# Hybrid layer mixing retention, gated delta-net and MoBA attention heads

A Trainium2 kernel in raw Bass, and a series of changes to it. Each change is traced through the code, then its result is given.

The kernel projects a 256-token input through streamed weight tiles, mixes eight pairs of heads and projects the result back. The tensor engine runs the projection as a list of units, 64 per group, in the four `pj` PSUM banks, and the mixing matmuls of the previous pair go between those units in the four `mx` banks. Each compute engine walks the same unit numbers with its own `advance` or `stream`, so that splitting weights into high and low parts, evacuating `pj` into `raw` and the mixing steps interleave by the offsets in `U_GDN`, `U_RET` and `U_MOBA`. Pair p is mixed from unit 128 * (p + 1), while groups 2p + 2 and 2p + 3 are projected. Named semaphores with counts per pair, head or level order the engines, and nothing else does.

## The inputs

The reference program's inputs, by name, type and shape:

~~~text
x: float32 [1, 256, 2048]
norm_w: float32 [1, 2048]
w_in: float32 [1, 2048, 8204]
conv_w: float32 [1, 4, 2304]
a_log: float32 [1, 6]
dt_bias: float32 [1, 6]
ret_norm_w: float32 [1, 4, 128]
gdn_norm_w: float32 [1, 128]
q_norm_w: float32 [1, 128]
k_norm_w: float32 [1, 128]
w_out: float32 [1, 2048, 2048]
~~~

## The kernel

This version passes the check below. Parts that the changes do not touch are left out, as marked.

~~~python
from contextlib import ExitStack
import numpy as np
import concourse.bass as bass
from concourse import mybir
F32 = mybir.dt.float32
F32R = mybir.dt.float32r
ALU = mybir.AluOpType
ACT = mybir.ActivationFunctionType
AX = mybir.AxisListType
P = 128
D = 2048
T = 256
C = T // P
KC = D // P
RET, GDN, MOBA = 4, 6, 6
RET_COL = 0
GDN_COL = 4 * RET * P
AB_COL = GDN_COL + 4 * GDN * P
MOBA_COL = AB_COL + 2 * GDN
AB = 2 * GDN
EPS = 1e-6
SCALE = float(P) ** -0.5
CONV = 4
PAD = CONV - 1
TK = 2
TPH = KC // TK
UPT = 4 * TK
HEADS = RET + GDN + MOBA
GROUPS = HEADS + D // 512
NRAW, NSPLIT, LEAD = 8, 4, 3
TILES = GROUPS * TPH
PAIRS = [("gdn", 0), ("gdn", 1), ("gdn", 2), ("ret", 0), ("ret", 1), ("moba", 0), ("moba", 1), ("moba", 2)]
Y_BLOCK = {"ret": 0, "gdn": RET, "moba": RET + GDN}
VEC_LO = (1, 3, 5, 7)
LOW_AT = 4
LEVELS = 7
HALF = P // 2
K_ID, K_UP, K_ONE = 0, P, 2 * P
K_POW = 3 * P
K_FIRST = K_POW + 8
K_LEVEL = K_FIRST
K_DECAY = K_LEVEL + (LEVELS - 1) * P
K_DIST = K_DECAY + RET * P
K_FIRST_T = K_DIST + 3 * P
K_STACK = K_FIRST_T + HALF
K_KDEC = K_STACK + HALF
K_QDEC = K_KDEC + RET
K_COLS = K_QDEC + RET
R_NORM = 0
R_CONV = R_NORM + KC
R_RET = R_CONV + CONV * 3 * GDN
R_GDN = R_RET + RET
R_Q = R_GDN + 1
R_K = R_Q + 1
R_ROWS = R_K + 1
U_GDN = {"gram": 15, "vtok": 22, "t5": 73}
for _l in range(1, LEVELS):
    U_GDN[f"x{_l}"] = 22 + 9 * _l
    U_GDN[f"y{_l}"] = 25 + 9 * _l
U_GDN.update(x6=77, y6=80, v0=84, s1=89, ks=93, v1=98, o=103)
U_FIRST = 90
U_TAIL = 12
U_RET = {"gram": 18, "s1": 24, "qs": 30, "o": 30, "tr": 46}
U_MOBA = {"nrm": 8, "bc": 16, "score": 22, "pt": 40, "o": 48}
def constants():
    t = np.zeros((P, K_COLS), np.float64)
    p, c = np.arange(P)[:, None], np.arange(P)[None, :]
    t[:, K_ID:K_ID + P] = p == c
    t[:, K_UP:K_UP + P] = p <= c
    t[:, K_ONE:K_ONE + P] = 1
    for l in range(1, LEVELS):
        b = 2 ** l
        t[:, K_LEVEL + (l - 1) * P:K_LEVEL + l * P] = ((p // b) % 2 == 1) & (c // b == p // b - 1)
    for h in range(RET):
        lg = np.log1p(-2.0 ** (-5.0 - h))
        t[:, K_DECAY + h * P:K_DECAY + (h + 1) * P] = np.where(c >= p, np.exp(np.maximum(c - p, 0) * lg), 0) * SCALE
        t[:, K_KDEC + h] = np.exp((P - 1 - np.arange(P)) * lg) * SCALE
        t[:, K_QDEC + h] = np.exp((np.arange(P) + 1) * lg)
    c2 = np.arange(HALF)[None, :]
    t[:, K_FIRST_T:K_FIRST_T + HALF] = np.where((c2 % 2 == 1) & (p % HALF == c2 - 1), -1, 0)
    t[:, K_STACK:K_STACK + HALF] = p % HALF == c2
    s = np.arange(2 * P)[None, :]
    t[:, K_DIST:K_DIST + P] = np.where(c <= p, c - p, -1e30)
    t[:, K_DIST + P:K_DIST + 3 * P] = np.where(s <= p + P, s - p - P, -1e30)
    t[:, K_POW:K_POW + 8] = -0.5
    return t.astype(np.float32)
def layer(nc, x, norm_w, w_in, conv_w, a_log, dt_bias, ret_norm_w, gdn_norm_w, q_norm_w, k_norm_w, w_out,
          table, out):
    ctx = ExitStack()
    with ctx:
        def sb(name, shape, dt=F32):
            return ctx.enter_context(nc.sbuf_tensor(name, shape, dt))
        sems = {}
        def S(name):
            if name not in sems:
                sems[name] = ctx.enter_context(nc.semaphore(name))
            return sems[name]
# ... lines 98 to 137 left out
        pj = [ctx.enter_context(nc.psum_tensor(f"pj{s}", [P, 512], F32)) for s in range(4)]
        mx = [ctx.enter_context(nc.psum_tensor(f"mx{s}", [P, 512], F32)) for s in range(4)]
# ... lines 140 to 147 left out
        def h_tmp(k, n=1):
            buf = (cv, th)[k // 2 % 6 // 3]
            at = k // 2 % 3 * 512 + k % 2 * T
            return buf[:, at:at + n * T]
        def four(ap):
            return ap.rearrange("p (n c) -> p n c", c=P)
        def stacked(bank):
            return bank[:, 0:4 * HALF].rearrange("p (n c) -> p n c", n=4)
        A_G, A_BETA, A_GC, A_NGC, A_EGC, A_NEGC, A_GL, A_Z, A_E, A_U, A_L, A_T1, A_T2, A_T3, A_ELAST, A_TB = range(16)
        def chunk_in(h, s, c):
            return raw[:, h, s, PAD + c * P:PAD + (c + 1) * P]
        def lo_count(n, vec):
            v = n // TPH * len(VEC_LO) + sum(q < n % TPH for q in VEC_LO)
            return v if vec else n - v
# ... lines 162 to 166 left out
        def wait_used(eng, n):
# ... lines 168 to 172 left out
            else:
                eng.wait_ge(S("out_psum"), 2 * (g + 1 - HEADS))
        def evacuated(v):
            head, rest = divmod(v + 6, 64)
            return (head - 1, rest // 2) if 0 < head <= HEADS and rest < 8 and rest % 2 == 0 else None
        def low_part(eng, n, name):
            eng.wait_ge(S("hi_done"), n + 1)
            eng.tensor_tensor(w_lo[:, n % NSPLIT, :], w_raw[:, n % NRAW, :],
                              w_hi[:, n % NSPLIT, :].bitcast(F32), ALU.subtract).then_inc(S(name), 1)
# ... lines 182 to 236 left out
        def _(act):
# ... lines 238 to 243 left out
            def evacuate_low(g, s):
                act.wait_ge(S("proj_done"), 4 * g + s + 1)
                act.activation(ev_lo[:, s, :], pj[s][:, T:2 * T], ACT.Copy).then_inc(S("ev_lo_done"), 1)
# ... lines 247 to 252 left out
            def advance(u):
                for v in range(pos[0], min(u, 64 * GROUPS)):
                    if evacuated(v):
                        evacuate_low(*evacuated(v))
                    if v % UPT == 0 and v // UPT + LEAD < TILES:
                        high_part(v // UPT + LEAD)
                    if v > 64 * HEADS and v % 64 == 0:
                        send(2 * (v // 64 - HEADS) - 2)
                        send(2 * (v // 64 - HEADS) - 1)
                pos[0] = max(pos[0], u)
# ... lines 263 to 301 left out
            def split_y(p, y0):
                act.wait_ge(S("yf_done"), p + 1)
                act.activation(yT[:, y0:y0 + 2, 0, :], yf[:, :, :], ACT.Copy).then_inc(S("y_hi"), 1)
            def tail(p):
                if p and PAIRS[p - 1][0] == "gdn":
                    split_y(p - 1, Y_BLOCK["gdn"] + 2 * PAIRS[p - 1][1])
            def decay_exp(j):
                act.wait_ge(S("clip_done"), 4 * (j + 1))
                act.activation(ee[:, :, :], dd[:, :, :], ACT.Exp).then_inc(S("exp_decay"), 1)
            def tanh_first(j):
                act.wait_ge(S("conv_v"), 2 * j + 1)
                th3, cv3 = (b[:, :].rearrange("p (h s t) -> p h s t", h=2, s=3) for b in (th, cv))
                act.activation(th3[:, 0], cv3[:, 0], ACT.Tanh, scale=0.5).then_inc(S("tanh_kq"), 1)
            def mix_gdn(p, j, base):
                U = {k: base + v for k, v in U_GDN.items()}
# ... lines 317 to 332 left out
                advance(U["vtok"])
                act.wait_ge(S("vtok"), j + 1)
                act.wait_ge(S("g_scalars"), j + 1)
                for n in range(4):
                    act.activation(vr[:, n, :], mx[2][:, n * P:(n + 1) * P], ACT.Copy,
                                   scale=sm[:, 40 + n:41 + n]).then_inc(S("vr"), 1)
                def widen(dst, src, wide, name):
                    for a in (0, HALF):
                        part = src[a:a + HALF, :, a:a + HALF] if wide else src[a:a + HALF, :, :]
                        act.activation(dst[a:a + HALF, :, a:a + HALF], part, ACT.Copy).then_inc(S(name), 1)
                if j == 0:
                    act.wait_ge(S("wide_zero"), 2)
# ... lines 345 to 352 left out
                act.wait_ge(S("gtr"), j + 1)
                act.activation(gm[0:HALF, :, :], stacked(mx[2])[0:HALF], ACT.Copy).then_inc(S("gm_last"), 1)
                widen(gt, gs, False, "gt_wide")
                advance(U["v0"])
                act.wait_ge(S("v0s"), 2 * j + 2)
                for h in range(2):
                    act.activation(v0[:, h, :], mx[3][:, h * P:(h + 1) * P], ACT.Copy,
                                   scale=sm[:, 44 + 2 * h:45 + 2 * h]).then_inc(S("v0"), 1)
                advance(U["s1"])
                act.wait_ge(S("s1_psum"), j + 1)
# ... lines 363 to 365 left out
                for h in range(2):
                    act.activation(v1[:, h, :], mx[1][:, (2 + h) * P:(3 + h) * P], ACT.Copy,
                                   scale=sm[:, 45 + 2 * h:46 + 2 * h]).then_inc(S("v1"), 1)
                advance(U["o"])
                act.wait_ge(S("o_psum"), p + 1)
# ... lines 371 to 374 left out
            def squares(p):
                act.wait_ge(S("os_full"), p + 1)
                for n in range(4):
                    act.wait_ge(S("os_sq"), 4 * p + n) if 4 * p + n else None
                    act.activation(xs[:, 0, :], os_[:, n // 2, n % 2, :], ACT.Square,
                                   accum_out=sm[:, 48 + n:49 + n]).then_inc(S("os_sq"), 1)
            def mix_ret(p, j, base):
                U = {k: base + v for k, v in U_RET.items()}
                advance(base + 1)
                tail(p)
                gate_tanh(p)
                advance(U["gram"])
                act.wait_ge(S("r_vtok"), j + 1)
                act.activation(vr[:, :, :], four(mx[1][:, :]), ACT.Copy).then_inc(S("r_vr"), 1)
                for h in range(2):
                    act.activation(ktok[:, h, :], mx[2][:, h * P:(h + 1) * P], ACT.Copy,
                                   scale=cst[:, K_KDEC + 2 * j + h:K_KDEC + 2 * j + h + 1]).then_inc(S("r_ktok"), 1)
                advance(U["s1"])
                act.wait_ge(S("r_s1_psum"), j + 1)
                act.activation(st[:, :, :], mx[3][:, 0:2 * P].rearrange("p (h c) -> p h c", h=2), ACT.Copy).then_inc(S("r_st"), 1)
                advance(U["o"])
                act.wait_ge(S("o_psum"), p + 1)
                act.activation(os_[:, :, :, :], mx[2][:, :].rearrange("p (h c e) -> p h c e", h=2, c=C), ACT.Copy).then_inc(S("os"), 1)
                squares(p)
                advance(U["tr"])
                split_y(p, Y_BLOCK["ret"] + 2 * j)
            def mix_moba(p, j, base):
                U = {k: base + v for k, v in U_MOBA.items()}
# ... lines 403 to 405 left out
                for h in range(2):
                    act.wait_ge(S("evac"), 8 * p + 4 * h + 2)
                    act.activation(sq[:, h].rearrange("p c k t -> p (c k t)").rearrange("p (s t) -> p s t", s=2),
                                   raw[:, h, 0:2, PAD:], ACT.Square).then_inc(S("m_sq"), 1)
# ... lines 410 to 424 left out
                    act.activation(pr[:, h, a:b], lg[:, h, a:b], ACT.Exp, bias=sm[:, 72 + n:73 + n],
                                   accum_out=sm[:, 76 + n:77 + n]).then_inc(S("m_exp"), 1)
                advance(U["pt"])
                act.wait_ge(S("pt_psum"), 2 * j + 1)
                act.activation(kq[:, 0].rearrange("p c k t -> p (c k t)")[:, 0:3 * P], mx[2][:, 0:3 * P], ACT.Copy).then_inc(S("pt_a"), 1)
                advance(U["o"])
                split_y(p, Y_BLOCK["moba"] + 2 * j)
            advance(U_FIRST)
            decay_exp(0)
            tanh_first(0)
            advance(128)
            for p, (kind, j) in enumerate(PAIRS):
                {"gdn": mix_gdn, "ret": mix_ret, "moba": mix_moba}[kind](p, j, 128 * (p + 1))
                advance(128 * (p + 2))
            advance(64 * GROUPS)
            send(6)
            send(7)
            act.wait_ge(S("out_sent0"), 64)
            act.wait_ge(S("out_sent1"), 64)
        @block.gpsimd
        def _(pool):
            pos = [0]
            def advance(u):
                for v in range(pos[0], min(u, 64 * GROUPS)):
                    n = v // UPT + LEAD
                    if v % UPT == 0 and n < TILES and n % TPH not in VEC_LO:
                        low_part(pool, n, "lo_pool")
                pos[0] = max(pos[0], u)
            def power(dst, src, n):
                return pool.tensor_tensor(sm[:, dst:dst + n], sm[:, src:src + n], cst[:, K_POW:K_POW + n], ALU.pow)
# ... lines 455 to 464 left out
            def split_y(p, y0):
                pool.wait_ge(S("y_hi"), p + 1)
                pool.tensor_tensor(yT[:, y0:y0 + 2, 1, :], yf[:, :, :], yT[:, y0:y0 + 2, 0, :].bitcast(F32),
                                   ALU.subtract).then_inc(S("y_lo"), 1)
            def tail(p):
                if p and PAIRS[p - 1][0] == "gdn":
                    split_y(p - 1, Y_BLOCK["gdn"] + 2 * PAIRS[p - 1][1])
            def rms_power(p):
                pool.wait_ge(S("o_ms"), p + 1)
                power(56, 52, 4).then_inc(S("o_pow"), 1)
            def mix_gdn(p, j, base):
                U = {k: base + v for k, v in U_GDN.items()}
                advance(base + 1)
                advance(U["gram"])
                pool.wait_ge(S("g_norm"), j + 1)
                power(32, 24, 8).then_inc(S("g_pow"), 1)
                tail(p)
                advance(U["o"])
                rms_power(p)
            def mix_ret(p, j, base):
                U = {k: base + v for k, v in U_RET.items()}
                advance(base + 1)
                tail(p)
                advance(U["o"])
                rms_power(p)
                advance(U["tr"])
                split_y(p, Y_BLOCK["ret"] + 2 * j)
            def mix_moba(p, j, base):
                U = {k: base + v for k, v in U_MOBA.items()}
# ... lines 494 to 501 left out
                advance(128 * (p + 2))
            advance(64 * GROUPS)
        @block.vector
        def _(dve):
            pos = [0]
            def evacuate(g, s):
                dve.wait_ge(S("ev_lo_done"), 4 * g + s + 1)
                if g == 0 and s == 0:
                    dve.wait_ge(S("pad_zero"), 1)
                dve.tensor_tensor(raw[:, g % 2, s, PAD:], pj[s][:, 0:T], ev_lo[:, s, :], ALU.add).then_inc(S("evac"), 1)
            def residual(n):
                g, c = n // 2, n % 2
                dve.wait_ge(S("out_psum"), n + 1)
                dve.wait_ge(S(f"xr_in{n % 3}"), 16 * (n // 3 + 1))
                if n >= 2:
                    dve.wait_ge(S(f"out_sent{n % 2}"), 16 * (n // 2))
                dve.tensor_tensor(sq[:, n % 2].rearrange("p c k t -> p (c k t)"), pj[n % 4][:, :],
                                  cv[:, (n % 3) * 512:(n % 3 + 1) * 512], ALU.add).then_inc(S("out_ready"), 1)
            def advance(u):
                for v in range(pos[0], min(u, 64 * GROUPS)):
                    if evacuated(v):
                        evacuate(*evacuated(v))
                    n = v // UPT + LEAD
                    if v % UPT == LOW_AT and n < TILES and n % TPH in VEC_LO:
                        low_part(dve, n, "lo_vec")
                    if v > 64 * HEADS and v % 64 == 0:
                        residual(2 * (v // 64 - HEADS) - 2)
                        residual(2 * (v // 64 - HEADS) - 1)
                pos[0] = max(pos[0], u)
# ... lines 531 to 542 left out
            dve.wait_ge(S("norm_psum"), 1)
            dve.tensor_copy(pcol[:, 0:KC], mx[3][:, 0:KC]).then_inc(S("norm_cols"), 1)
            dve.wait_ge(S("rstd_psum"), 1)
            dve.tensor_copy(rstd_row, mx[3][:, 0:T]).then_inc(S("rstd_row"), 1)
            dve.wait_ge(S("rstd_row"), 1)
            def norm_two(b):
                dve.wait_ge(S("hT_psum"), b + 1)
                if b >= 6:
                    dve.wait_ge(S("h_hi"), 2 * (b - 6) + 2)
                    dve.wait_ge(S("h_lo"), 2 * (b - 6) + 2)
                dve.tensor_tensor(h_tmp(2 * b, 2).rearrange("p (k t) -> p k t", k=2),
                                  (pj + mx)[b][:, :].rearrange("p (k t) -> p k t", k=2),
                                  rstd_row.unsqueeze(1).broadcast_to([P, 2, T]), ALU.mult).then_inc(S("h_tmp"), 1)
            norm_two(0)
            norm_two(1)
            for k in range(KC):
                dve.wait_ge(S("h_hi"), k + 1)
                dve.scalar_tensor_tensor(hT[:, k, 1, :], h_tmp(k), pcol[:, R_NORM + k:R_NORM + k + 1],
                                         hT[:, k, 0, :].bitcast(F32), ALU.mult, ALU.subtract).then_inc(S("h_lo"), 1)
                if k == 1:
                    low_part(dve, 1, "lo_vec")
                if k % 2 and k // 2 + 2 < KC // 2:
                    norm_two(k // 2 + 2)
                if k % 2:
                    advance(UPT * (k // 2))
            dve.wait_ge(S("wab_hi_done"), 1)
            dve.tensor_tensor(wab_lo[:, :, :], wab[:, :, :], wab_hi[:, :, :].bitcast(F32), ALU.subtract).then_inc(S("wab_lo_done"), 1)
            advance(66)
            dve.wait_ge(S("params_psum"), 1)
            dve.tensor_copy(pcol[:, KC:], mx[2][:, KC:R_ROWS]).then_inc(S("param_cols"), 1)
            dve.wait_ge(S("param_cols"), 1)
            dve.wait_ge(S("cst_in"), 16)
            dve.wait_ge(S("cst_in2"), 16)
            steps = [0]
            def link(ins):
                steps[0] += 1
                ins.then_inc(S("ab_step"), 1)
                dve.wait_ge(S("ab_step"), steps[0])
            def over_chunks(ap):
                return ap.unsqueeze(1).broadcast_to([P, C, GDN])
# ... lines 583 to 588 left out
            dve.wait_ge(S("exp_z"), 1)
            dve.tensor_scalar(ab[:, A_U], ab[:, A_E], 1.0, None, ALU.add).then_inc(S("one_plus"), 1)
            dve.wait_ge(S("one_plus"), 1)
            link(dve.tensor_scalar(ab[:, A_T2], ab[:, A_U], 1.0, None, ALU.subtract))
# ... lines 593 to 599 left out
            link(dve.tensor_tensor(ab[:, A_T2], ab[:, A_T2], over_chunks(sm[:, 16:16 + GDN]), ALU.mult))
            dve.tensor_scalar(ab[:, A_G], ab[:, A_T2], -1.0, None, ALU.mult).then_inc(S("g_done"), 1)
            dve.wait_ge(S("tanh_b"), 1)
            dve.tensor_scalar(ab[:, A_BETA], ab[:, A_TB], 0.5, 0.5, ALU.mult, ALU.add).then_inc(S("beta_done"), 1)
# ... lines 604 to 606 left out
            link(dve.tensor_scalar(ab[:, A_NGC], ab[:, A_GC], -1.0, None, ALU.mult))
            dve.tensor_tensor(ab[:, A_T2, 0, :], mx[1][:, C * GDN:(C + 1) * GDN], ab[:, A_GC, 0, :], ALU.subtract).then_inc(S("gc_done"), 1)
            dve.wait_ge(S("egc_done"), 2)
            link(dve.tensor_scalar(ab[:, A_NEGC], ab[:, A_EGC], -1.0, None, ALU.mult))
            dve.tensor_tensor(sm[:, 22:23], pcol[:, R_Q:R_Q + 1], pcol[:, R_K:R_K + 1], ALU.mult).then_inc(S("wqk0"), 1)
            dve.wait_ge(S("wqk0"), 1)
            dve.tensor_scalar(sm[:, 23:24], sm[:, 22:23], SCALE, None, ALU.mult).then_inc(S("wqk"), 1)
            dve.tensor_scalar(sm[:, 96:96 + RET + 1], pcol[:, R_RET:R_GDN + 1], 0.5, None, ALU.mult).then_inc(S("halfw"), 1)
            def gate(p):
                dve.wait_ge(S("tanh_z"), p + 1)
                dve.scalar_tensor_tensor(zg[:, :, :], zg[:, :, :], 1.0, raw[:, :, 3, PAD:], ALU.add, ALU.mult).then_inc(S("zg"), 1)
            def mean_square(p, gdn):
                dve.wait_ge(S("os_sq"), 4 * p + 4)
                if gdn:
                    dve.tensor_tensor(sm[:, 104:108], sm[:, 48:52], sm[:, 112:116], ALU.mult).then_inc(S("o_ms0"), 1)
                    dve.wait_ge(S("o_ms0"), p + 1)
                    dve.tensor_scalar(sm[:, 52:56], sm[:, 104:108], EPS, None, ALU.add).then_inc(S("o_ms"), 1)
                else:
                    dve.tensor_scalar(sm[:, 52:56], sm[:, 48:52], 1.0 / P, EPS, ALU.mult, ALU.add).then_inc(S("o_ms"), 1)
            def norm_out(p, gdn):
# ... lines 627 to 632 left out
                dve.tensor_tensor(on[:, :, :, :].rearrange("p h c e -> p (h c) e"), os_[:, :, :, :].rearrange("p h c e -> p (h c) e"),
                                  sm[:, 60:64].unsqueeze(2).broadcast_to([P, 4, P]), ALU.mult).then_inc(S("on"), 1)
            def tail(p):
                if p and PAIRS[p - 1][0] == "gdn":
                    gated_pair(p - 1, mx[2], [sm[:, 96 + RET:97 + RET]] * 2)
            def tail_norm(p):
                if p and PAIRS[p - 1][0] == "gdn":
                    norm_out(p - 1, True)
            th3, cv3 = (b[:, :].rearrange("p (h s t) -> p h s t", h=2, s=3) for b in (th, cv))
            def conv(p, j, h, s):
                dst = cv3[:, h, {0: 1, 1: 0, 2: 2}[s]]
                dve.wait_ge(S("evac"), 8 * p + 4 * h + s + 1)
                for k in range(CONV):
                    tap = pcol[:, R_CONV + k * 3 * GDN + s * GDN + 2 * j + h:][:, 0:1]
                    if k == 0:
                        ins = dve.tensor_scalar(dst, raw[:, h, s, 0:T], tap, None, ALU.mult)
                    else:
                        conv_step[0] += 1
                        ins.then_inc(S("conv_step"), 1)
                        dve.wait_ge(S("conv_step"), conv_step[0])
                        ins = dve.scalar_tensor_tensor(dst, raw[:, h, s, k:k + T], tap, dst, ALU.mult, ALU.add)
                return ins
            def conv_kq(p, j, h):
                conv(p, j, h, 1).then_inc(S("conv_one"), 1)
                conv(p, j, h, 0).then_inc(S("conv_kq"), 1)
            def silu_kq(j, h):
                dve.wait_ge(S("tanh_kq"), 2 * j + h + 1)
                for i in range(2):
                    dve.scalar_tensor_tensor(kq[:, h, :, i, :], th3[:, h, i].rearrange("p (c t) -> p c t", c=C), 1.0,
                                             cv3[:, h, i].rearrange("p (c t) -> p c t", c=C), ALU.add, ALU.mult).then_inc(S("silu_kq"), 1)
            def decay_clip(j):
                dve.wait_ge(S("gcb"), j + 1)
                for n in range(4):
                    h, c = n // 2, n % 2
                    dve.tensor_scalar(dd[:, n, :], mx[3][:, n * P:(n + 1) * P], ab[:, A_NGC, c, 2 * j + h:2 * j + h + 1], 0.0,
                                      ALU.add, ALU.min).then_inc(S("clip_done"), 1)
            def decay_mask(j):
                dve.wait_ge(S("exp_decay"), j + 1)
                dve.tensor_tensor(er[:, :, :], ee[:, :, :], upper.unsqueeze(1).broadcast_to([P, 4, P]), ALU.mult).then_inc(S("er1"), 1)
            def mix_gdn(p, j, base):
                U = {k: base + v for k, v in U_GDN.items()}
                advance(base + 1)
                conv(p, j, 1, 1).then_inc(S("conv_one"), 1)
                conv(p, j, 1, 0).then_inc(S("conv_kq"), 1)
                tail_norm(p)
                silu_kq(j, 1)
                conv(p, j, 1, 2).then_inc(S("conv_v"), 1)
                advance(base + 9)
                dve.wait_ge(S("tanh_v"), j + 1)
                dve.scalar_tensor_tensor(vT[:, :, :], th3[:, :, 2], 1.0, cv3[:, :, 2], ALU.add, ALU.mult).then_inc(S("silu_v"), 1)
                advance(U["gram"])
                dve.wait_ge(S("gram"), j + 1)
                dve.tensor_scalar(sm[:, 24:32], mx[3][:, 2 * P:2 * P + 8], 4 * EPS, None, ALU.add).then_inc(S("g_norm"), 1)
                tail(p)
                dve.wait_ge(S("g_pow"), j + 1)
# ... lines 688 to 692 left out
                dve.scalar_tensor_tensor(sm[:, 40:44], nk, 0.5, rk, ALU.mult, ALU.mult).then_inc(S("g_scalars"), 1)
                dve.tensor_scalar(sm[:, 108:112], rq, SCALE, None, ALU.mult).then_inc(S("g_q"), 1)
                dve.wait_ge(S("g_q"), j + 1)
                dve.scalar_tensor_tensor(sm[:, 112:116], sm[:, 108:112], 1.0 / P, sm[:, 108:112], ALU.mult, ALU.mult).then_inc(S("g_q2"), 1)
# ... lines 697 to 705 left out
                for a in (0, HALF):
                    first = cst[a:a + HALF, K_FIRST_T:K_FIRST_T + HALF].unsqueeze(1).broadcast_to([HALF, 4, HALF])
                    dve.tensor_tensor(gs[a:a + HALF, :, :], mT[a:a + HALF, :, a:a + HALF], first, ALU.mult).then_inc(S("gs_pairs"), 1)
                dve.wait_ge(S("gs_pairs"), 2 * j + 2)
                stack = cst[:, K_STACK:K_STACK + HALF].unsqueeze(1).broadcast_to([P, 4, HALF])
                dve.tensor_tensor(gs[:, :, :], gs[:, :, :], stack, ALU.add).then_inc(S("gs"), 1)
                def turn(l):
                    dve.wait_ge(S("gs"), 6 * j + l + 1)
                    dve.transpose(gm[:, :, :].rearrange("p n c -> p (n c)"), gs[:, :, :].rearrange("p n c -> p (n c)")).then_inc(S("gm"), 1)
                turn(0)
                for h in range(2):
                    dve.tensor_tensor(aT[:, 2 * h:2 * h + 2, :], mx[h][:, :].rearrange("p (c k t) -> p c k t", c=C, k=2)[:, :, 1],
                                      ee[:, 2 * h:2 * h + 2, :], ALU.mult).then_inc(S("at"), 1)
                for h in range(2):
                    dve.scalar_tensor_tensor(sm[:, 116 + h:117 + h], rk[:, 2 * h:2 * h + 1], ab[:, A_ELAST, 0, 2 * j + h:2 * j + h + 1],
                                             sm[:, 44 + 2 * h:45 + 2 * h], ALU.mult, ALU.mult).then_inc(S("g_el"), 1)
                gate(p)
                for l in range(1, LEVELS):
                    advance(U[f"x{l}"])
                    dve.wait_ge(S("x_psum"), (LEVELS - 1) * j + l)
                    mask = cst[:, K_LEVEL + (l - 1) * P:K_LEVEL + l * P].rearrange("p (a c) -> p a c", a=2)
                    dve.tensor_tensor(xs[:, :, :].rearrange("p n (a c) -> p n a c", a=2),
                                      stacked(mx[0]).unsqueeze(2).broadcast_to([P, 4, 2, HALF]),
                                      mask.unsqueeze(1).broadcast_to([P, 4, 2, HALF]), ALU.mult).then_inc(S("xs"), 1)
                    advance(U[f"y{l}"])
                    dve.wait_ge(S("y_psum"), (LEVELS - 1) * j + l)
                    if l < LEVELS - 1:
                        dve.tensor_tensor(gs[:, :, :], gs[:, :, :], stacked(mx[1]), ALU.subtract).then_inc(S("gs"), 1)
                        if l < 5:
                            turn(l)
                        if j + 1 < GDN // 2:
                            if l == 1:
                                decay_clip(j + 1)
                            elif l == 2:
                                decay_mask(j + 1)
                            elif l == 5:
                                conv(p + 1, j + 1, 0, 1).then_inc(S("conv_one"), 1)
                    else:
                        dve.tensor_scalar(gt[0:HALF, :, HALF:P], stacked(mx[1])[0:HALF], -1.0, None, ALU.mult).then_inc(S("gt_done"), 1)
                        if j + 1 < GDN // 2:
                            conv(p + 1, j + 1, 0, 0).then_inc(S("conv_kq"), 1)
                advance(U["v0"])
                dve.wait_ge(S("v0_psum"), j + 1)
                dve.wait_ge(S("g_el"), 2 * j + 2)
                for h in range(2):
                    dve.tensor_scalar(v0s[:, h, :], mx[3][:, h * P:(h + 1) * P], sm[:, 116 + h:117 + h], None, ALU.mult).then_inc(S("v0s"), 1)
                advance(U["ks"])
                dve.wait_ge(S("ks_psum"), j + 1)
                dve.wait_ge(S("vr"), 4 * j + 4)
                for h in range(2):
                    dve.scalar_tensor_tensor(vr[:, 2 * h + 1, :], mx[0][:, h * P:(h + 1) * P], ab[:, A_NEGC, 1, 2 * j + h:2 * j + h + 1],
                                             vr[:, 2 * h + 1, :], ALU.mult, ALU.add).then_inc(S("vr1"), 1)
                if j + 1 < GDN // 2:
                    conv(p + 1, j + 1, 0, 2).then_inc(S("conv_v"), 1)
                advance(U["o"])
                dve.wait_ge(S("os"), p + 1)
# ... lines 762 to 768 left out
            def gated_pair(p, psum, weights):
                dve.wait_ge(S("otr"), p + 1)
                dve.wait_ge(S("zg"), p + 1)
                for h in range(2):
                    ins = dve.scalar_tensor_tensor(yf[:, h, :], psum[:, h * T:(h + 1) * T], weights[h], zg[:, h, :], ALU.mult, ALU.mult)
                    if h == 1:
                        ins.then_inc(S("yf_done"), 1)
            def mix_ret(p, j, base):
                U = {k: base + v for k, v in U_RET.items()}
                advance(base + 1)
                tail_norm(p)
                tail(p)
                gate(p)
                advance(U["gram"])
                dve.wait_ge(S("r_gram"), j + 1)
                for h in range(2):
                    dec = cst[:, K_DECAY + (2 * j + h) * P:K_DECAY + (2 * j + h + 1) * P].unsqueeze(1).broadcast_to([P, C, P])
                    dve.tensor_tensor(aT[:, 2 * h:2 * h + 2, :], mx[0][:, h * T:(h + 1) * T].rearrange("p (c t) -> p c t", c=C), dec,
                                      ALU.mult).then_inc(S("r_at"), 1)
                advance(U["o"])
                dve.wait_ge(S("os"), p + 1)
                for h in range(2):
                    ins = dve.scalar_tensor_tensor(os_[:, h, 1, :], mx[3][:, (2 + h) * P:(3 + h) * P],
                                                   cst[:, K_QDEC + 2 * j + h:K_QDEC + 2 * j + h + 1],
                                                   os_[:, h, 1, :], ALU.mult, ALU.add)
                ins.then_inc(S("os_full"), 1)
                mean_square(p, False)
                norm_out(p, False)
                advance(U["tr"])
                gated_pair(p, mx[0], [sm[:, 96 + 2 * j + h:97 + 2 * j + h] for h in range(2)])
            def mix_moba(p, j, base):
                U = {k: base + v for k, v in U_MOBA.items()}
# ... lines 801 to 822 left out
                for h in range(2):
# ... lines 824 to 826 left out
                    for c in range(C):
                        a, b = (0, P) if c == 0 else (P, 3 * P)
                        n = 2 * h + c
                        dve.tensor_scalar(pr[:, h, a:b], pr[:, h, a:b], sm[:, 88 + n:89 + n], None, ALU.mult).then_inc(S("m_prob"), 1)
                advance(U["pt"])
                dve.wait_ge(S("pt_psum"), 2 * j + 2)
                dve.tensor_copy(kq[:, 1].rearrange("p c k t -> p (c k t)")[:, 0:3 * P], mx[0][:, 0:3 * P]).then_inc(S("pt_v"), 1)
                advance(U["o"])
                dve.wait_ge(S("otr"), p + 1)
                dve.wait_ge(S("zg"), p + 1)
                dve.scalar_tensor_tensor(yf[:, :, :], mx[1][:, :].rearrange("p (h t) -> p h t", h=2), 0.5, zg[:, :, :],
                                         ALU.mult, ALU.mult).then_inc(S("yf_done"), 1)
            conv_step = [0]
            conv_kq(0, 0, 0)
            conv(0, 0, 0, 2).then_inc(S("conv_v"), 1)
            advance(U_FIRST)
            decay_clip(0)
            decay_mask(0)
            silu_kq(0, 0)
            advance(128)
            for p, (kind, j) in enumerate(PAIRS):
                {"gdn": mix_gdn, "ret": mix_ret, "moba": mix_moba}[kind](p, j, 128 * (p + 1))
                advance(128 * (p + 2))
            advance(64 * GROUPS)
            residual(6)
            residual(7)
        @block.tensor
        def _(pe):
            pos = [0]
            def unit(v):
# ... lines 857 to 862 left out
                if g < HEADS:
# ... lines 864 to 870 left out
                    if first and g:
                        pe.wait_ge(S("evac"), 4 * (g - 1) + s + 1)
                    cols = slice(s * P, (s + 1) * P)
                    def low(**kw):
                        return pe.matmul(pj[s][:, 0:T], lo[:, k, cols], hT[:, kc, 0, :], **kw)
                    def high(**kw):
                        return pe.matmul(pj[s][:, :], hi[:, k, cols], hT[:, kc].rearrange("p a t -> p (a t)"), **kw)
# ... lines 878 to 882 left out
                        high(start=first, stop=False)
                        ins = low(start=False, stop=False)
                else:
                    k, c, half = r // 4, r // 2 % 2, r % 2
                    kc = (t % TPH) * TK + k
                    first, last = kc == 0, kc == KC - 1
                    bank = pj[(2 * (g - HEADS) + c) % 4]
                    if first and half == 0:
                        if g == HEADS:
                            pe.wait_ge(S("evac"), 4 * HEADS)
                        elif g >= HEADS + 2:
                            pe.wait_ge(S("out_ready"), 2 * (g - HEADS - 2) + c + 1)
                    if kc % 2 == 0 and half == 0 and c == 0 and g == HEADS:
                        block_ready(kc // 2)
                    tok = slice(c * P, (c + 1) * P)
                    if half == 0:
                        ins = pe.matmul(bank[:, :], yT[:, kc, 0, tok], hi[:, k, :], start=first, stop=False)
                    else:
                        pe.matmul(bank[:, :], yT[:, kc, 1, tok], hi[:, k, :], start=False, stop=False)
# ... lines 902 to 906 left out
            def block_ready(b):
# ... lines 908 to 910 left out
                pe.wait_ge(S("y_lo"), p + 1)
            def stream(u):
                for v in range(pos[0], min(u, 64 * GROUPS)):
                    unit(v)
                pos[0] = max(pos[0], u)
# ... lines 916 to 927 left out
            pe.wait_ge(S("norm_in"), 16)
            pe.transpose(mx[3][:, 0:KC], prow[0:KC, :], ident[0:KC, 0:KC]).then_inc(S("norm_psum"), 1)
            pe.wait_ge(S("norm_cols"), 1)
            pe.wait_ge(S("rstd_done"), 1)
# ... lines 932 to 955 left out
            for c in range(C):
                pe.matmul(mx[1][:, c * GDN:(c + 1) * GDN], upper, ab[:, A_G, c, :], start=True, stop=True)
            pe.matmul(mx[1][:, C * GDN:(C + 1) * GDN], ones, ab[:, A_G, 0, :], start=True, stop=True).then_inc(S("cum_psum"), 1)
            def decay_rows(j):
                if j:
                    pe.wait_ge(S("ktok"), j)
                for n in range(4):
                    h, c = n // 2, n % 2
                    ins = pe.matmul(mx[3][:, n * P:(n + 1) * P], ab[:, A_GC, c, 2 * j + h:2 * j + h + 1].broadcast_to([P, P]), ident,
                                    start=True, stop=True)
                ins.then_inc(S("gcb"), 1)
            def mix_gdn(p, j, base):
                U = {k: base + v for k, v in U_GDN.items()}
                tail(p, base)
                stream(U["gram"])
                if j == 0:
                    pe.wait_ge(S("clip_done"), 4)
                pe.wait_ge(S("silu_kq"), 4 * j + 4)
                for h in range(2):
                    for c in range(C):
                        pe.matmul(mx[h][:, c * T:(c + 1) * T], kq[:, h, c, 0, :], kq[:, h, c].rearrange("p k t -> p (k t)"),
                                  start=True, stop=True)
                    pe.transpose(mx[3][:, h * P:(h + 1) * P], kq[:, h, 0, 0, :], ident)
                pe.wait_ge(S("sq"), 2 * j + 2)
                for h in range(2):
                    for c in range(C):
                        for i in range(2):
                            at = 2 * P + 4 * h + 2 * c + i
                            ins = pe.matmul(mx[3][:, at:at + 1], sq[:, h, c, i, :], ones[:, 0:1], start=True, stop=True)
                ins.then_inc(S("gram"), 1)
                stream(U["vtok"])
                pe.wait_ge(S("silu_v"), j + 1)
                if p:
                    pe.wait_ge(S("yf_done"), p)
                for n in range(4):
                    ins = pe.transpose(mx[2][:, n * P:(n + 1) * P], vT[:, n // 2, (n % 2) * P:(n % 2 + 1) * P], ident)
                ins.then_inc(S("vtok"), 1)
                def col(bank, n):
                    return bank[:, n * HALF:(n + 1) * HALF]
                for l in range(1, LEVELS):
# ... lines 996 to 1026 left out
                pe.wait_ge(S("gt_done"), j + 1)
                pe.wait_ge(S("clip_done"), 4 * min(j + 2, GDN // 2))
                pe.wait_ge(S("ktok"), j + 1)
                for h in range(2):
# ... lines 1031 to 1046 left out
                    ins = pe.matmul(mx[1][:, (2 + h) * P:(3 + h) * P], gt[:, 2 * h + 1, :], vr[:, 2 * h + 1, :], start=True, stop=True)
                ins.then_inc(S("v1_psum"), 1)
                stream(U["o"])
                pe.wait_ge(S("v0"), 2 * j + 2)
                pe.wait_ge(S("v1"), 2 * j + 2)
                for h in range(2):
                    for c, v in enumerate((v0, v1)):
                        ins = pe.matmul(mx[2][:, (2 * h + c) * P:(2 * h + c + 1) * P], aT[:, 2 * h + c, :], v[:, h, :], start=True, stop=True)
                ins.then_inc(S("o_psum"), 1)
            def tail(p, base):
                if p and PAIRS[p - 1][0] == "gdn":
                    stream(base + U_TAIL)
                    out_transposes(p - 1, mx[2])
            def out_transposes(p, bank):
                pe.wait_ge(S("on"), p + 1)
                for n in range(4):
                    ins = pe.transpose(bank[:, n * P:(n + 1) * P], on[:, n // 2, n % 2, :], ident)
                ins.then_inc(S("otr"), 1)
            def mix_ret(p, j, base):
                U = {k: base + v for k, v in U_RET.items()}
                tail(p, base)
                stream(U["gram"])
                pe.wait_ge(S("evac"), 8 * p + 8)
                pe.wait_ge(S("yf_done"), p)
                for h in range(2):
                    for c in range(C):
                        n = 2 * h + c
                        ins = pe.matmul(mx[0][:, n * P:(n + 1) * P], chunk_in(h, 1, c), chunk_in(h, 0, c), start=True, stop=True)
                ins.then_inc(S("r_gram"), 1)
                for h in range(2):
                    for c in range(C):
                        n = 2 * h + c
                        pe.transpose(mx[1][:, n * P:(n + 1) * P], chunk_in(h, 2, c), ident)
                    ins = pe.transpose(mx[2][:, h * P:(h + 1) * P], chunk_in(h, 1, 0), ident)
                ins.then_inc(S("r_vtok"), 1)
                stream(U["s1"])
                pe.wait_ge(S("r_vr"), j + 1)
                pe.wait_ge(S("r_ktok"), 2 * j + 2)
                for h in range(2):
                    ins = pe.matmul(mx[3][:, h * P:(h + 1) * P], ktok[:, h, :], vr[:, 2 * h, :], start=True, stop=True)
                ins.then_inc(S("r_s1_psum"), 1)
                stream(U["qs"])
                pe.wait_ge(S("r_st"), j + 1)
                for h in range(2):
                    pe.matmul(mx[3][:, (2 + h) * P:(3 + h) * P], chunk_in(h, 0, 1), st[:, h, :], start=True, stop=True)
                pe.wait_ge(S("r_at"), 2 * j + 2)
                for n in range(4):
                    ins = pe.matmul(mx[2][:, n * P:(n + 1) * P], aT[:, n, :], vr[:, n, :], start=True, stop=True)
                ins.then_inc(S("o_psum"), 1)
                stream(U["tr"])
                out_transposes(p, mx[0])
            def mix_moba(p, j, base):
                U = {k: base + v for k, v in U_MOBA.items()}
                pr = th[:, 6 * P:12 * P].rearrange("p (h c) -> p h c", h=2)
                pt = [kq[:, h].rearrange("p c k t -> p (c k t)") for h in range(2)]
                stream(U["nrm"])
                pe.wait_ge(S("evac"), 8 * p + 8)
                pe.wait_ge(S("yf_done"), p)
                pe.wait_ge(S("m_sq"), 2 * j + 2)
# ... lines 1106 to 1147 left out
_INS = ['x', 'norm_w', 'w_in', 'conv_w', 'a_log', 'dt_bias', 'ret_norm_w', 'gdn_norm_w', 'q_norm_w', 'k_norm_w',
        'w_out']
def kernel(**inputs):
# ... lines 1151 to 1156 left out
    for name in _INS:
        a = _np.ascontiguousarray(inputs[name])
        arrays[f"in_{name}_dram"] = a
        args.append(nc.dram_tensor(f"in_{name}_dram", a.shape, _mybir.dt.from_np(a.dtype), kind="ExternalInput").ap())
    arrays["table_dram"] = constants()
    args.append(nc.dram_tensor("table_dram", (P, K_COLS), F32, kind="ExternalInput").ap())
    args.append(nc.dram_tensor("out_0_dram", (1, T, D), F32, kind="ExternalOutput").ap())
# ... lines 1164 to 1167 left out
~~~

## The check

Each version is built for the chip and then run in the instruction-level simulator with its race detector on. The run must end, and the outputs must be finite and agree with the reference within bounds. A version can fail by a data race (a PSUM bank conflict among them), a semaphore race, a deadlock, NaN or inf, wrong values, a read of memory that it has not written, or a refusal by the build. The simulator fills memory that was never written with NaN and refuses most reads of bytes that still belong to an earlier tile.

## Change 1, to the kernel above

~~~diff
--- before.py
+++ after.py
@@ -738,12 +738,12 @@
                                 decay_clip(j + 1)
                             elif l == 2:
                                 decay_mask(j + 1)
+                            elif l == 4:
+                                conv(p + 1, j + 1, 0, 1).then_inc(S("conv_one"), 1)
                             elif l == 5:
-                                conv(p + 1, j + 1, 0, 1).then_inc(S("conv_one"), 1)
+                                conv(p + 1, j + 1, 0, 0).then_inc(S("conv_kq"), 1)
                     else:
                         dve.tensor_scalar(gt[0:HALF, :, HALF:P], stacked(mx[1])[0:HALF], -1.0, None, ALU.mult).then_inc(S("gt_done"), 1)
-                        if j + 1 < GDN // 2:
-                            conv(p + 1, j + 1, 0, 0).then_inc(S("conv_kq"), 1)
                 advance(U["v0"])
                 dve.wait_ge(S("v0_psum"), j + 1)
                 dve.wait_ge(S("g_el"), 2 * j + 2)
~~~

The first-half convolutions of the next GDN pair are issued one level earlier in `mix_gdn`'s loop, at `l == 4` and `l == 5` instead of `l == 5` and the last level. Two things are to be checked: whether `advance(U["y4"])` has already issued the evacuation that `conv(p + 1, j + 1, 0, 1)` awaits on `evac`, and whether every reader of `cv3[:, 0]` has finished by then.

`evacuated` places slot s of group g at v = 64 * (g + 1) - 6 + 2 * s. For group 2p + 2 and base = 128 * (p + 1) that is base + 58, + 60, + 62 and + 64. `U["y4"]` is base + 25 + 36 = base + 61, and `advance` handles every v below it, so slots 0 and 1 are already on the DVE queue at `l == 4`. `conv(p + 1, j + 1, 0, 1)` waits for `evac` at 8p + 10, which is slot 1's increment; the slot 0 convolution at `l == 5` waits for 8p + 9. Both counts come from instructions ahead on the same queue.

The two convolutions write `cv3[:, 0, 0]` and `cv3[:, 0, 1]`. Their printed readers are `tanh_first(j)` and `silu_kq(j, 0)`, and the latter waits on `tanh_kq`. `silu_kq` rises four times a pair; the tensor engine waits for 4 * j + 4 before the matmuls that raise `gram`, and DVE waits for `gram` at j + 1 ahead of the level loop. `silu_v` reads only index 2. All readers are therefore finished, and `conv_one` still rises before `conv_kq`.

Verdict: it passes the check.

Result: the version passed the check.

## Change 2, to the kernel above

~~~diff
--- before.py
+++ after.py
@@ -53,13 +53,13 @@
 R_Q = R_GDN + 1
 R_K = R_Q + 1
 R_ROWS = R_K + 1
-U_GDN = {"gram": 15, "vtok": 22, "t5": 73}
+U_GDN = {"gram": 18, "tail": 20, "vtok": 25, "t5": 77}
 for _l in range(1, LEVELS):
-    U_GDN[f"x{_l}"] = 22 + 9 * _l
-    U_GDN[f"y{_l}"] = 25 + 9 * _l
-U_GDN.update(x6=77, y6=80, v0=84, s1=89, ks=93, v1=98, o=103)
-U_FIRST = 90
-U_TAIL = 12
+    U_GDN[f"x{_l}"] = 29 + 8 * _l
+    U_GDN[f"y{_l}"] = 33 + 8 * _l
+U_GDN.update(x6=81, y6=85, v0=90, s1=95, ks=99, v1=103, o=108)
+U_FIRST = 98
+U_TAIL = 10
 U_RET = {"gram": 18, "s1": 24, "qs": 30, "o": 30, "tr": 46}
 U_MOBA = {"nrm": 8, "bc": 16, "score": 22, "pt": 40, "o": 48}
 def constants():
@@ -559,10 +559,12 @@
                 dve.wait_ge(S("h_hi"), k + 1)
                 dve.scalar_tensor_tensor(hT[:, k, 1, :], h_tmp(k), pcol[:, R_NORM + k:R_NORM + k + 1],
                                          hT[:, k, 0, :].bitcast(F32), ALU.mult, ALU.subtract).then_inc(S("h_lo"), 1)
-                if k == 1:
+                if k < 2:
+                    norm_two(k + 2)
+                elif k % 2 and k // 2 + 3 < KC // 2:
+                    norm_two(k // 2 + 3)
+                if k == 3:
                     low_part(dve, 1, "lo_vec")
-                if k % 2 and k // 2 + 2 < KC // 2:
-                    norm_two(k // 2 + 2)
                 if k % 2:
                     advance(UPT * (k // 2))
             dve.wait_ge(S("wab_hi_done"), 1)
@@ -838,9 +840,10 @@
                                          ALU.mult, ALU.mult).then_inc(S("yf_done"), 1)
             conv_step = [0]
             conv_kq(0, 0, 0)
-            conv(0, 0, 0, 2).then_inc(S("conv_v"), 1)
             advance(U_FIRST)
             decay_clip(0)
+            advance(U_FIRST + 4)
+            conv(0, 0, 0, 2).then_inc(S("conv_v"), 1)
             decay_mask(0)
             silu_kq(0, 0)
             advance(128)
@@ -983,6 +986,7 @@
                             at = 2 * P + 4 * h + 2 * c + i
                             ins = pe.matmul(mx[3][:, at:at + 1], sq[:, h, c, i, :], ones[:, 0:1], start=True, stop=True)
                 ins.then_inc(S("gram"), 1)
+                tail(p, U["tail"])
                 stream(U["vtok"])
                 pe.wait_ge(S("silu_v"), j + 1)
                 if p:
@@ -1053,9 +1057,9 @@
                     for c, v in enumerate((v0, v1)):
                         ins = pe.matmul(mx[2][:, (2 * h + c) * P:(2 * h + c + 1) * P], aT[:, 2 * h + c, :], v[:, h, :], start=True, stop=True)
                 ins.then_inc(S("o_psum"), 1)
-            def tail(p, base):
+            def tail(p, u):
                 if p and PAIRS[p - 1][0] == "gdn":
-                    stream(base + U_TAIL)
+                    stream(u)
                     out_transposes(p - 1, mx[2])
             def out_transposes(p, bank):
                 pe.wait_ge(S("on"), p + 1)
@@ -1064,7 +1068,7 @@
                 ins.then_inc(S("otr"), 1)
             def mix_ret(p, j, base):
                 U = {k: base + v for k, v in U_RET.items()}
-                tail(p, base)
+                tail(p, base + U_TAIL)
                 stream(U["gram"])
                 pe.wait_ge(S("evac"), 8 * p + 8)
                 pe.wait_ge(S("yf_done"), p)
~~~

The unit schedule is retuned, `norm_two` runs further ahead, the first `conv_v` convolution moves later, and the tensor engine's `mix_gdn` gains `tail(p, U["tail"])` after `gram`. Two things are to be checked: whether `otr` rises once per pair, so that `gated_pair`'s wait covers the transposes it reads from `mx[2]`, and whether each `h_tmp` slot is consumed before `norm_two` refills it.

`out_transposes` waits for `on`, writes four blocks of `mx[2]` and raises `otr` by one. The diff adds `tail(p, U["tail"])` after `gram`, but the call `tail(p, base)` at the head of the tensor engine's `mix_gdn` is not among the removed lines. With p = 1 both calls run `out_transposes(0, mx[2])`: the first brings `otr` to 1 before `gram`, the second to 2 after it.

On DVE, `tail(1)` follows the wait for `gram`, and `gated_pair(0, mx[2], ...)` waits for `otr` at 0 + 1, which the first set has met. Meanwhile the tensor engine streams two units to `U["tail"]`, finds `on` at 1 already and writes `mx[2]` again. DVE's knowledge of that queue ends at `gram`, so its read for `yf` and the second set of transposes have no order. The Trainium skill's PSUM page says that the hardware neither arbitrates nor stalls two engines in one bank and quadrant.

The `h_tmp` slots hold: slot b % 6 is refilled only by `norm_two(6)` and `norm_two(7)`, at k = 7 and k = 9, behind waits for `h_hi` and `h_lo` at 2 and 4. The collision on `mx[2]` remains.

Verdict: it fails with a data race.

Result: the version failed with a data race.

~~~text
PsumBankConflict: PSUM bank conflict (core 0): DVE READ(mx2) and the earlier PE WRITE(mx2) both use PSUM bank 6, partitions 0-31, and nothing orders them: the earlier instruction is PE instruction #741 and engine DVE is only synchronized with PE instructions through #733. Two engines may not access one 2048-byte PSUM bank within the same 32-partition quadrant at the same time, reads included and whether or not their bytes overlap (here partitions 0-127 on PE and 0-127 on DVE): the bank is one single-ported RAM per partition and the hardware does not arbitrate. On trn2 the NEFF runs to completion and NRT reports TRAINIUM_NC_ERROR_TYPE_PSUM_COLLISION (NRT_EXEC_COMPLETED_WITH_ERR, code 1004), a colliding read can return corrupted data and a colliding Activation or DVE write is mostly dropped; measured for every pairing of a PE write, an Activation read or write and a DVE read or write in one block, clean across quadrants and across banks. Order the two with a semaphore wait, or put them on different banks. (neuron-cc's scheduler fences such pairs, in a pass concourse does not run; Tile serializes the accesses to each PSUM bank.)
[cut]
~~~

## Change 3, to the kernel above

~~~diff
--- before.py
+++ after.py
@@ -53,13 +53,13 @@
 R_Q = R_GDN + 1
 R_K = R_Q + 1
 R_ROWS = R_K + 1
-U_GDN = {"gram": 15, "vtok": 22, "t5": 73}
+U_GDN = {"gram": 18, "tail": 20, "vtok": 25, "t5": 77}
 for _l in range(1, LEVELS):
-    U_GDN[f"x{_l}"] = 22 + 9 * _l
-    U_GDN[f"y{_l}"] = 25 + 9 * _l
-U_GDN.update(x6=77, y6=80, v0=84, s1=89, ks=93, v1=98, o=103)
-U_FIRST = 90
-U_TAIL = 12
+    U_GDN[f"x{_l}"] = 29 + 8 * _l
+    U_GDN[f"y{_l}"] = 33 + 8 * _l
+U_GDN.update(x6=81, y6=85, v0=90, s1=95, ks=99, v1=103, o=108)
+U_FIRST = 98
+U_TAIL = 10
 U_RET = {"gram": 18, "s1": 24, "qs": 30, "o": 30, "tr": 46}
 U_MOBA = {"nrm": 8, "bc": 16, "score": 22, "pt": 40, "o": 48}
 def constants():
@@ -559,10 +559,12 @@
                 dve.wait_ge(S("h_hi"), k + 1)
                 dve.scalar_tensor_tensor(hT[:, k, 1, :], h_tmp(k), pcol[:, R_NORM + k:R_NORM + k + 1],
                                          hT[:, k, 0, :].bitcast(F32), ALU.mult, ALU.subtract).then_inc(S("h_lo"), 1)
-                if k == 1:
+                if k < 2:
+                    norm_two(k + 2)
+                elif k % 2 and k // 2 + 3 < KC // 2:
+                    norm_two(k // 2 + 3)
+                if k == 3:
                     low_part(dve, 1, "lo_vec")
-                if k % 2 and k // 2 + 2 < KC // 2:
-                    norm_two(k // 2 + 2)
                 if k % 2:
                     advance(UPT * (k // 2))
             dve.wait_ge(S("wab_hi_done"), 1)
@@ -838,9 +840,10 @@
                                          ALU.mult, ALU.mult).then_inc(S("yf_done"), 1)
             conv_step = [0]
             conv_kq(0, 0, 0)
-            conv(0, 0, 0, 2).then_inc(S("conv_v"), 1)
             advance(U_FIRST)
             decay_clip(0)
+            advance(U_FIRST + 4)
+            conv(0, 0, 0, 2).then_inc(S("conv_v"), 1)
             decay_mask(0)
             silu_kq(0, 0)
             advance(128)
@@ -889,7 +892,9 @@
                     bank = pj[(2 * (g - HEADS) + c) % 4]
                     if first and half == 0:
                         if g == HEADS:
-                            pe.wait_ge(S("evac"), 4 * HEADS)
+                            pe.wait_ge(S("evac"), 4 * (HEADS - 1) + c + 1)
+                        elif g == HEADS + 1:
+                            pe.wait_ge(S("evac"), 4 * (HEADS - 1) + c + 3)
                         elif g >= HEADS + 2:
                             pe.wait_ge(S("out_ready"), 2 * (g - HEADS - 2) + c + 1)
                     if kc % 2 == 0 and half == 0 and c == 0 and g == HEADS:
@@ -966,7 +971,6 @@
                 ins.then_inc(S("gcb"), 1)
             def mix_gdn(p, j, base):
                 U = {k: base + v for k, v in U_GDN.items()}
-                tail(p, base)
                 stream(U["gram"])
                 if j == 0:
                     pe.wait_ge(S("clip_done"), 4)
@@ -983,6 +987,7 @@
                             at = 2 * P + 4 * h + 2 * c + i
                             ins = pe.matmul(mx[3][:, at:at + 1], sq[:, h, c, i, :], ones[:, 0:1], start=True, stop=True)
                 ins.then_inc(S("gram"), 1)
+                tail(p, U["tail"])
                 stream(U["vtok"])
                 pe.wait_ge(S("silu_v"), j + 1)
                 if p:
@@ -1053,9 +1058,9 @@
                     for c, v in enumerate((v0, v1)):
                         ins = pe.matmul(mx[2][:, (2 * h + c) * P:(2 * h + c + 1) * P], aT[:, 2 * h + c, :], v[:, h, :], start=True, stop=True)
                 ins.then_inc(S("o_psum"), 1)
-            def tail(p, base):
+            def tail(p, u):
                 if p and PAIRS[p - 1][0] == "gdn":
-                    stream(base + U_TAIL)
+                    stream(u)
                     out_transposes(p - 1, mx[2])
             def out_transposes(p, bank):
                 pe.wait_ge(S("on"), p + 1)
@@ -1064,7 +1069,7 @@
                 ins.then_inc(S("otr"), 1)
             def mix_ret(p, j, base):
                 U = {k: base + v for k, v in U_RET.items()}
-                tail(p, base)
+                tail(p, base + U_TAIL)
                 stream(U["gram"])
                 pe.wait_ge(S("evac"), 8 * p + 8)
                 pe.wait_ge(S("yf_done"), p)
~~~

The schedule is retuned, `norm_two` runs further ahead, the GDN `tail` on the tensor engine moves behind `gram`, and the first output groups wait on `evac` bank by bank. Two things are to be checked: whether each new `evac` count covers the `pj` bank about to be overwritten, and whether the moved `out_transposes` can complete without a circular wait among `gram`, `otr` and `yf_done`.

Output group g uses `pj[(2 * (g - HEADS) + c) % 4]`: group 16 takes banks 0 and 1, group 17 banks 2 and 3. Group 15 evacuates `pj[s]` with count 4 * 15 + s + 1. The new waits are 61 + c for group 16, slots 0 and 1, and 63 + c for group 17, slots 2 and 3, so each names its own bank's evacuation. `evacuate` itself waits for `ev_lo_done`, so ScalarE's read of that bank is covered as well. From group 18 on, `out_ready` guards the banks.

In `mix_gdn` the tensor engine waits for `silu_kq` at 4 * j + 4, raises `gram`, then waits for `on` at p. DVE issues `tail_norm(p)`, which raises `on`, before `silu_kq(j, 1)` and before its own wait for `gram`. After `gram`, DVE waits for `otr` and raises `yf_done`; the tensor engine waits for `yf_done` only after raising `otr`. The chain is `on`, `gram`, `otr`, `yf_done`, with no edge back. The `gram` matmuls use `mx[0]`, `mx[1]` and `mx[3]`, and the `vtok` transposes into `mx[2]` follow `yf_done`.

Verdict: it passes the check.

Result: the version passed the check.

## Change 4, on top of change 3

~~~diff
--- before.py
+++ after.py
@@ -1058,9 +1058,9 @@
                     for c, v in enumerate((v0, v1)):
                         ins = pe.matmul(mx[2][:, (2 * h + c) * P:(2 * h + c + 1) * P], aT[:, 2 * h + c, :], v[:, h, :], start=True, stop=True)
                 ins.then_inc(S("o_psum"), 1)
-            def tail(p, u):
+            def tail(p, base):
                 if p and PAIRS[p - 1][0] == "gdn":
-                    stream(u)
+                    stream(base + U_TAIL)
                     out_transposes(p - 1, mx[2])
             def out_transposes(p, bank):
                 pe.wait_ge(S("on"), p + 1)
@@ -1069,7 +1069,7 @@
                 ins.then_inc(S("otr"), 1)
             def mix_ret(p, j, base):
                 U = {k: base + v for k, v in U_RET.items()}
-                tail(p, base + U_TAIL)
+                tail(p, base)
                 stream(U["gram"])
                 pe.wait_ge(S("evac"), 8 * p + 8)
                 pe.wait_ge(S("yf_done"), p)
~~~

The tensor engine's `tail` again adds `U_TAIL` to its argument, while `mix_gdn` still passes `U["tail"]` and `mix_ret` passes `base`. Two things are to be checked: whether the weight tiles up to `U["tail"] + U_TAIL` are prepared before the other engines block on `otr` or `yf_done`, and whether the `vtok` transposes into `mx[2]` still follow `gated_pair`'s read.

In `mix_gdn` the argument is `U["tail"]` = base + 20, so `stream(base + U_TAIL)` inside `tail` now runs to base + 30 before `out_transposes`. Units base + 18 to base + 29 lie in weight tiles base/8 + 2 and base/8 + 3. The later tile is 3 modulo `TPH`, so it is in `VEC_LO` and DVE makes its low part at v = base + 4. That falls within `advance(base + 9)`, ahead of DVE's waits for `gram` and `otr`, and `low_part` there waits for the tile's `hi_done`. When DVE stops for `otr`, both parts of the tile exist. No unit in the range is a group's first, so none waits on `evac`. `mix_ret` passes `base` and streams to base + 10, the same unit as in the version it starts from.

After the transposes, `stream(U["vtok"])`, base + 25, has nothing left to issue. The tensor engine then waits for `silu_v` and for `yf_done` at p. `gated_pair(p - 1, mx[2], ...)` raises `yf_done` with its second, last read of `mx[2]`, on VectorE's strict FIFO. The `vtok` transposes start after that read, and the next key, `x1` at 37, still rises.

Verdict: it passes the check.

Result: the version passed the check.

## Change 5, on top of change 3

~~~diff
--- before.py
+++ after.py
@@ -58,7 +58,7 @@
     U_GDN[f"x{_l}"] = 29 + 8 * _l
     U_GDN[f"y{_l}"] = 33 + 8 * _l
 U_GDN.update(x6=81, y6=85, v0=90, s1=95, ks=99, v1=103, o=108)
-U_FIRST = 98
+U_FIRST = 94
 U_TAIL = 10
 U_RET = {"gram": 18, "s1": 24, "qs": 30, "o": 30, "tr": 46}
 U_MOBA = {"nrm": 8, "bc": 16, "score": 22, "pt": 40, "o": 48}
@@ -431,6 +431,7 @@
                 split_y(p, Y_BLOCK["moba"] + 2 * j)
             advance(U_FIRST)
             decay_exp(0)
+            advance(U_FIRST + 18)
             tanh_first(0)
             advance(128)
             for p, (kind, j) in enumerate(PAIRS):
@@ -508,6 +509,8 @@
                 dve.wait_ge(S("ev_lo_done"), 4 * g + s + 1)
                 if g == 0 and s == 0:
                     dve.wait_ge(S("pad_zero"), 1)
+                if g >= 2 and s == 3:
+                    dve.wait_ge(S("zg"), g // 2)
                 dve.tensor_tensor(raw[:, g % 2, s, PAD:], pj[s][:, 0:T], ev_lo[:, s, :], ALU.add).then_inc(S("evac"), 1)
             def residual(n):
                 g, c = n // 2, n % 2
@@ -721,7 +724,6 @@
                 for h in range(2):
                     dve.scalar_tensor_tensor(sm[:, 116 + h:117 + h], rk[:, 2 * h:2 * h + 1], ab[:, A_ELAST, 0, 2 * j + h:2 * j + h + 1],
                                              sm[:, 44 + 2 * h:45 + 2 * h], ALU.mult, ALU.mult).then_inc(S("g_el"), 1)
-                gate(p)
                 for l in range(1, LEVELS):
                     advance(U[f"x{l}"])
                     dve.wait_ge(S("x_psum"), (LEVELS - 1) * j + l)
@@ -735,6 +737,8 @@
                         dve.tensor_tensor(gs[:, :, :], gs[:, :, :], stacked(mx[1]), ALU.subtract).then_inc(S("gs"), 1)
                         if l < 5:
                             turn(l)
+                        if l == 3:
+                            gate(p)
                         if j + 1 < GDN // 2:
                             if l == 1:
                                 decay_clip(j + 1)
@@ -839,12 +843,14 @@
                 dve.scalar_tensor_tensor(yf[:, :, :], mx[1][:, :].rearrange("p (h t) -> p h t", h=2), 0.5, zg[:, :, :],
                                          ALU.mult, ALU.mult).then_inc(S("yf_done"), 1)
             conv_step = [0]
-            conv_kq(0, 0, 0)
             advance(U_FIRST)
             decay_clip(0)
-            advance(U_FIRST + 4)
+            conv(0, 0, 0, 1).then_inc(S("conv_one"), 1)
+            conv(0, 0, 0, 0).then_inc(S("conv_kq"), 1)
+            advance(U_FIRST + 10)
             conv(0, 0, 0, 2).then_inc(S("conv_v"), 1)
             decay_mask(0)
+            advance(U_FIRST + 18)
             silu_kq(0, 0)
             advance(128)
             for p, (kind, j) in enumerate(PAIRS):
~~~

The first pair's convolutions, tanh and silu are respaced around an earlier `U_FIRST`, `gate(p)` moves behind level 3, and `evacuate` waits on `zg` for `s == 3`. Two things are to be checked: whether `gate(p)` is always issued before the evacuation that waits for its `zg` count, and whether the startup waits on `clip_done`, `conv_v` and `tanh_kq` can all be met in the new order.

`evacuate` waits for `zg` at g // 2, that is p + 1 for groups 2p + 2 and 2p + 3, and `gate(p)` raises `zg` to p + 1 on the same queue. Slot 3 of group 2p + 2 falls at base + 64. In `mix_gdn`, `gate(p)` follows `advance(U["y3"])`, up to 57, and base + 64 comes in `advance(U["y4"])`, up to 65. `mix_ret` calls `gate(p)` after `advance(base + 1)`. In `mix_moba`, DVE already waits for `zg` at p + 1 after `advance(U["o"])`, base + 48. Group 2p + 3 follows at the next pair's base. No wait precedes its gate.

At startup ScalarE advances to 94, waits for `clip_done` at 4, advances to 112 and waits for `conv_v` at 1. DVE advances to 94, clips, runs two convolutions on slots evacuated before unit 66, then advances to 104. There v = 100 needs tile 15's `hi_done`, made at v = 96 behind ScalarE's clip wait, which is met. `conv_v` follows; only then does DVE wait for `exp_decay` and, after unit 112, for `tanh_kq`. Each wait rests on work issued earlier.

Verdict: it passes the check.

Result: the version passed the check.

## Change 6, to the kernel above

~~~diff
--- before.py
+++ after.py
@@ -76,9 +76,8 @@
         t[:, K_DECAY + h * P:K_DECAY + (h + 1) * P] = np.where(c >= p, np.exp(np.maximum(c - p, 0) * lg), 0) * SCALE
         t[:, K_KDEC + h] = np.exp((P - 1 - np.arange(P)) * lg) * SCALE
         t[:, K_QDEC + h] = np.exp((np.arange(P) + 1) * lg)
-    c2 = np.arange(HALF)[None, :]
-    t[:, K_FIRST_T:K_FIRST_T + HALF] = np.where((c2 % 2 == 1) & (p % HALF == c2 - 1), -1, 0)
-    t[:, K_STACK:K_STACK + HALF] = p % HALF == c2
+    t[:, K_FIRST_T:K_FIRST_T + P] = np.where((c % 2 == 1) & (p == c - 1), -1, 0)
+    t[:, K_STACK:K_STACK + HALF] = p % HALF == np.arange(HALF)[None, :]
     s = np.arange(2 * P)[None, :]
     t[:, K_DIST:K_DIST + P] = np.where(c <= p, c - p, -1e30)
     t[:, K_DIST + P:K_DIST + 3 * P] = np.where(s <= p + P, s - p - P, -1e30)
~~~

`constants` fills `P` columns at `K_FIRST_T` with one full-width pattern in place of the folded `HALF`-column pattern, and writes `K_STACK` without `c2`. Two things are to be checked: whether both partition halves of `cst[:, K_FIRST_T:K_FIRST_T + HALF]` hold the values that the `gs` multiply needs, and whether the `K_STACK` columns hold their own pattern after both assignments.

The new pattern is -1 where c is odd and p equals c - 1, with c running over 128 columns. DVE reads only the first 64: `cst[a:a + HALF, K_FIRST_T:K_FIRST_T + HALF]` for a = 0 and a = `HALF`. In those columns c - 1 is at most 62. Partitions 0 to 63 therefore get their -1 entries, while partitions 64 to 127 can never match and hold zeros; the old pattern used `p % HALF` to repeat them there.

For a = `HALF` the multiply with `mT[a:a + HALF, :, a:a + HALF]` thus sets all of `gs[64:128]` to zero, and the addition of `stack` leaves the bare identity. The first-level coupling of tokens 64 and 65, 66 and 67, and so on is lost in the upper half of every chunk of all six GDN heads. Later levels start from this `gs` and carry the error on into the outputs, from token 65 on.

`K_STACK` is `K_FIRST_T` + 64, so the wide assignment spills over its columns, but the next line rewrites all 64 of them, and `K_KDEC` begins right behind. The stack pattern is intact; the values are wrong through the folded half alone.

Verdict: it gives wrong values.

Result: the version gave wrong values.

~~~text
output 0 (1, 256, 2048): relative error 2.595e-02 (under 2e-2 is asked for); farthest at (0, 65, 1504): 21.683578491210938 for 27.5412654876709
~~~
